# A change to a kernel

A Trainium2 kernel in raw Bass. Each change is traced through the code before it is run; then its result is given, and at the end why.

## The inputs

From the reference program:

~~~python
D_MODEL = 2048
BATCH = 1
SEQ = 512
DEPTH = 2
HEAD_DIM = 64
WA_HEADS = 12
WA_KV_HEADS = 4
WA_WIDTH = WA_HEADS * HEAD_DIM
WA_KV_WIDTH = WA_KV_HEADS * HEAD_DIM
WINDOW = 128
WA_BLOCK = 128
T5_BUCKETS = 32
T5_MAX_DIST = 128
ML_HEADS = 4
ML_HEAD_DIM = 128
ML_WIDTH = ML_HEADS * ML_HEAD_DIM
ML_CHUNK = 64
NA_HEADS = 12
NA_WIDTH = NA_HEADS * HEAD_DIM
GRID_W = 64
NA_KH_MAX = 8
NA_KW = 16
MIX_WIDTH = WA_WIDTH + ML_WIDTH + NA_WIDTH
IN_SIZES = (
    WA_WIDTH, WA_KV_WIDTH, WA_KV_WIDTH, WA_WIDTH,
    ML_WIDTH, ML_WIDTH, ML_WIDTH, ML_WIDTH, ML_WIDTH, 4 * ML_HEADS,
    NA_WIDTH, NA_WIDTH, NA_WIDTH, NA_WIDTH,
)
IN_WIDTH = sum(IN_SIZES)
DEEPNORM_ALPHA = (2 * DEPTH) ** 0.25
DEEPNORM_BETA = (8 * DEPTH) ** -0.25
LN_EPS = 1e-5
kernel_name = "hybrid_bidir_wgqa_mlstm_natten_deepnorm"
_drawn_inputs = setup_inputs
def setup_inputs(seed: int = 0) -> dict:
    key = jax.random.key(seed)
    ks = jax.random.split(key, 14)
    nrm = jax.random.normal
    f32 = jnp.float32
    x = nrm(ks[0], (BATCH, SEQ, D_MODEL), f32)
    emb_ln_g = 1.0 + 0.02 * nrm(ks[1], (D_MODEL,), f32)
    emb_ln_b = 0.02 * nrm(ks[2], (D_MODEL,), f32)
    w_in = nrm(ks[3], (DEPTH, D_MODEL, IN_WIDTH), f32) * (D_MODEL ** -0.5)
    b_in = 0.02 * nrm(ks[4], (DEPTH, IN_WIDTH), f32)
    w_out = nrm(ks[5], (DEPTH, MIX_WIDTH, D_MODEL), f32) * (MIX_WIDTH ** -0.5) * DEEPNORM_BETA
    b_out = 0.02 * nrm(ks[6], (DEPTH, D_MODEL), f32)
    ln_g = 1.0 + 0.02 * nrm(ks[7], (DEPTH, D_MODEL), f32)
    ln_b = 0.02 * nrm(ks[8], (DEPTH, D_MODEL), f32)
    t5_bias = 0.1 * nrm(ks[9], (T5_BUCKETS, WA_HEADS), f32)
    sink = 0.5 * nrm(ks[10], (DEPTH, WA_HEADS), f32)
    ml_f_bias = (jnp.linspace(3.0, 6.0, ML_HEADS, dtype=f32)[None, None, :]
                 + 0.1 * nrm(ks[11], (DEPTH, 2, ML_HEADS), f32))
    ml_norm_g = 1.0 + 0.02 * nrm(ks[12], (DEPTH, ML_WIDTH), f32)
    na_rpb = 0.1 * nrm(ks[13], (DEPTH, NA_HEADS, 2 * NA_KH_MAX - 1, 2 * NA_KW - 1), f32)
    return {"x": x, "emb_ln_g": emb_ln_g, "emb_ln_b": emb_ln_b, "w_in": w_in, "b_in": b_in,
            "w_out": w_out, "b_out": b_out, "ln_g": ln_g, "ln_b": ln_b, "t5_bias": t5_bias,
            "sink": sink, "ml_f_bias": ml_f_bias, "ml_norm_g": ml_norm_g, "na_rpb": na_rpb}
def setup_inputs(seed=0):
    import zlib
    import numpy as np
    out = dict(_drawn_inputs(seed))
    spreads = {}
    factors = {'t5_bias': 26.338, 'sink': 47.319, 'ml_norm_g': 8.0, 'na_rpb': 8.0}
    for name, (base, spread) in spreads.items():
        noise = np.random.default_rng([zlib.crc32(name.encode()), seed]).standard_normal(out[name].shape)
        drawn = base * np.exp(spread * noise) if base else spread * noise
        out[name] = __import__('jax').numpy.asarray(drawn.astype(out[name].dtype))
    for name, factor in factors.items():
        out[name] = (out[name] * factor).astype(out[name].dtype)
    return out
~~~

## The kernel

This version passes the check below. Parts that the changes do not touch are left out, as marked.

~~~python
import math
from contextlib import ExitStack
import numpy as np
import concourse.bass as bass
from concourse import mybir
F32 = mybir.dt.float32
F32R = mybir.dt.float32r
ACT = mybir.ActivationFunctionType
ALU = mybir.AluOpType
P = 128
S = 512
D = 2048
DEPTH = 2
KC = D // P
NTOK = S // P
ALPHA = (2 * DEPTH) ** 0.25
EPS = 1e-5
BIG = 1e30
T_PROJ = 62
T_OUT = 16
T_ALL = T_PROJ + T_OUT
HALVES = 2 * T_ALL
# ... lines 23 to 28 left out
UNITS = 8
NAW = 256
WAW = 384
NA_START = (0, 8, 24, 32)
NA_TABLE = (0, 1, 1, 2)
# ... lines 34 to 49 left out
def build(nc, x, wts, bcol, bout, lng, lnb, lngt, lnbt, t5, sink, fbias, mlg, rpb, c_ident, c_onehot, c_line,
          c_namask, c_diag, out, wline, nrm, grow):
    ctx = ExitStack()
    with ctx:
# ... lines 54 to 58 left out
        whi = [sb(f"whi{i}", [P, 1024], F32R) for i in range(4)]
        wlo = [sb(f"wlo{i}", [P, 1024], F32R) for i in range(4)]
        xh = sb("xh", [P, KC, S], F32R)
        xl = sb("xl", [P, KC, S], F32R)
        zy = sb("zy", [P, KC, S])
        rows = zy[:, :, :].rearrange("p (j c) s -> p j (c s)", j=NTOK)
        work = sb("work", [P, 6144])
        cb = [work[:, i * 2048:(i + 1) * 2048] for i in range(3)]
        toep = work[:, 0:768]
        bias = work[:, 768:2304]
# ... lines 69 to 73 left out
        on = work[:, 4608:5120]
# ... lines 75 to 109 left out
        stats = sb("stats", [P, 4 * 4 * 6])
        mv = sb("mv", [P, 4, 2])
        ve = sb("ve", [P, 4])
        lnv = sb("lnv", [P, 4])
        r0 = sb("r0", [P, 4])
        rt = sb("rt", [P, 4])
        rstd = sb("rstd", [P, 4])
        nmr = sb("nmr", [P, 4])
# ... lines 118 to 124 left out
        out_set = ((bS[1], bM, bP[0], bP[1]), (bS[0], bT[0], bT[1], bO))
# ... lines 126 to 128 left out
        raw_in = [sem(f"raw_in{i}") for i in range(2)]
        hi_ready = sem("hi_ready")
        lo_ready = sem("lo_ready")
        w_used = sem("w_used")
# ... lines 133 to 171 left out
        v_ln = sem("v_ln")
        v_rs = sem("v_rs")
        yh_ready = sem("yh_ready")
        yl_ready = sem("yl_ready")
        od = sem("od")
        oacc = sem("oacc")
        x_in = [sem(f"x_in{j}") for j in range(NTOK)]
        vec_in = sem("vec_in")
        ln_s = sem("ln_s")
        ln_d = sem("ln_d")
        ln_a = sem("ln_a")
# ... lines 183 to 188 left out
        fin_a = sem("fin_a")
        fin_p = sem("fin_p")
        fin_d = sem("fin_d")
# ... lines 192 to 205 left out
        FIN = 1408
# ... lines 207 to 210 left out
        def k_cols(t, j, na):
            if na:
                c0 = NA_START[j]
# ... lines 214 to 220 left out
        def _(sp):
            def weight(L, t, first=False):
                row = sp.snap((L * T_ALL + t) * P) if not isinstance(t, int) or not isinstance(L, int) else (L * T_ALL + t) * P
                if not first:
                    sp.wait_ge(lo_ready, L * HALVES + (t - 2) * 2 + 2)
                return row
            def load_weight(L, t, slot, first=False):
                row = weight(L, t, first)
                sp.dma_start(raw[slot][:, :], wts[bass.ds(row, P), :]).then_inc(raw_in[slot], 16)
            def load_rows(src, j):
                sp.dma_start(rows[:, j, :], src[j * P:(j + 1) * P, :]).then_inc(x_in[j], 16)
            def load_vector(i, src):
                sp.dma_start(cb[i], src.to_broadcast([P, D])).then_inc(vec_in, 16)
# ... lines 234 to 260 left out
            sp.dma_start(t5s[:, :], t5).then_inc(c_in, 16)
            sp.dma_start(onehot, c_onehot).then_inc(c_in, 16)
            sp.dma_start(linem, c_line).then_inc(c_in, 16)
# ... lines 264 to 270 stand in the diff
            sp.dma_start(wline, lines).then_inc(line_st, 16)
            sp.wait_ge(ready0, 1)
            with sp.Fori(0, DEPTH) as L:
# ... lines 274 to 276 left out
                sp.dma_start(gml[:, :], mlg[bass.ds(row128, P), :]).then_inc(l_in, 16)
                sp.dma_start(fb[0:4, :], fbias[bass.ds(fbo, 4), :]).then_inc(l_in, 16)
                sp.dma_start(fb[32:36, :], fbias[bass.ds(fbo + 4, 4), :]).then_inc(l_in, 16)
# ... lines 280 to 287 stand in the diff
                    load_weight(L, t, t % 2)
                sp.wait_ge(g_rows, L + 1)
                sp.dma_start(grow, gF[0:64, :]).then_inc(g_st, 16)
                with sp.Fori(0, 6) as p:
                    load_na_bias(L, p)
                    for i in range(4):
                        load_weight(L, p * 4 + (T_NA + i), i % 2)
                with sp.Fori(0, 2) as s:
                    t = T_WA
                    for b, n in enumerate((3, 3, 4)):
                        load_wa_bias(L, s, b)
                        for i in range(n):
                            load_weight(L, s * 10 + t, t % 2)
                            t += 1
                with sp.Fori(0, 3) as h:
                    load_gates(L, h)
                    for i in range(4):
                        load_weight(L, h * 4 + (T_ML + i), i % 2)
                load_gates(L, 3)
                t = T_PROJ
                for j in range(NTOK):
                    for _ in range(3 if j == 0 else 1):
                        load_weight(L, t, t % 2)
                        t += 1
                    in_dram, split = sp.to_reg(L * 64 + 64), sp.to_reg(L * 16 + (4 * j + 4))
                    sp.wait_ge(stored, in_dram)
                    sp.wait_ge(yl_ready, split)
                    load_rows(nrm, j)
# ... lines 316 to 324 stand in the diff
            for j in range(NTOK):
                sp.wait_ge(fin_p, j + 1)
                sp.dma_start(out[j * P:(j + 1) * P, FIN:D], rows[:, j, FIN:D]).then_inc(out_st, 16)
                sp.wait_ge(fin_d, j + 1)
                sp.dma_start(out[j * P:(j + 1) * P, 0:FIN], rows[:, j, 0:FIN]).then_inc(out_st, 16)
            sp.wait_ge(out_st, 128)
            sp.wait_ge(stored, 64 * DEPTH)
            sp.wait_ge(line_st, 16)
            sp.wait_ge(g_st, 16 * DEPTH)
        @block.gpsimd
        def _(pool):
# ... lines 336 to 338 left out
            def split_low(g, slot, halves=(0, 1)):
                for h in halves:
                    i = slot * 2 + h
                    pool.wait_ge(hi_ready, g * 2 + (h + 1))
                    pool.tensor_tensor(wlo[i][:, :], raw[slot][:, h * 1024:(h + 1) * 1024],
                                       whi[i][:, :].bitcast(F32), ALU.subtract).then_inc(lo_ready, 1)
            def x_low(L):
                for kc in XL_POOL:
                    i = kc // 4
                    if kc == 14:
                        split_low(L * T_ALL + 2, 0, (0,))
                    if kc % 4 == 3:
                        pool.wait_ge(xt_a, L * 4 + (i + 1))
                    else:
                        pool.wait_ge(xt_d, L * 12 + (3 * i + kc % 4 + 1))
# ... lines 354 to 371 stand in the diff
        @block.tensor
        def _(pe):
            def half(L, t, par, h, bank):
                i = par * 2 + h
                w_h = whi[i][:, :].rearrange("p (k c) -> p k c", c=P)
                w_l = wlo[i][:, :].rearrange("p (k c) -> p k c", c=P)
                for k in range(8):
                    kc = h * 8 + k
                    for n, (w, v) in enumerate(((w_h, xh), (w_h, xl), (w_l, xh))):
                        first = kc == 0 and n == 0
                        last = kc == KC - 1 and n == 2
                        if k == 0 and n == 0:
                            if first and bank is not None:
                                pe.wait_ge(evac, bank)
                            pe.wait_ge(lo_ready, L * HALVES + t * 2 + (h + 1))
                        mm = pe.matmul(bP[par][:, :], w[:, k, :], v[:, kc, :], start=first, stop=last)
                        if k == 7 and n == 2:
                            mm.then_inc(w_used, 1)
                        yield
            def feeder(L, tiles, par=0):
                def steps():
                    for i, t in enumerate(tiles):
                        for h in range(2):
                            yield from half(L, t, (i + par) % 2, h, L * EVACS + (t - 2))
                gen, total = steps(), 48 * len(tiles)
# ... lines 397 to 402 left out
            def v_transposes(na, first=bM):
                for n in range(8 if na else 4):
                    bank = first if n < 4 else bO
                    mm = pe.transpose(bank[:, (n % 4) * P:(n % 4 + 1) * P], vt[:, n * P:(n + 1) * P], ident[:, :])
                mm.then_inc(vtr, 1)
            def pair_body(L, pair, tiles, na, ev, zq, ks, b=0, vidx=None):
# ... lines 409 to 419 left out
                def turn(u):
                    pe.wait_ge(ex, u0 + (u + 1))
                    n = unit_keys(u % 4, na) // P
                    for i in range(n):
                        mm = pe.transpose(bT[u % 2][:, i * P:(i + 1) * P], prob[u % 2][:, i * P:(i + 1) * P], ident[:, :])
                    mm.then_inc(pt_done, 1)
                def values(u):
# ... lines 427 to 429 left out
                    for i in range(n):
# ... lines 431 to 434 left out
                        mm = pe.matmul(bO[:, j * P + 64 * hh:j * P + 64 * hh + 64], probT[u % 2][:, i * P:(i + 1) * P],
                                       vn[:, vi * P + c:vi * P + c + 64], start=(i == 0), stop=(i == n - 1))
                    mm.then_inc(pv, 1)
# ... lines 438 to 457 left out
                for j in range(4):
                    mm = pe.transpose(bM[:, j * P:(j + 1) * P], on[:, j * P:(j + 1) * P], ident[:, :])
                mm.then_inc(on_tr, 1)
            def ml_body(L, h, feed, ev, last=False):
                for k in range(SLOTS):
# ... lines 463 to 470 left out
                    if k < 4:
                        if k:
                            pe.wait_ge(ml_w, L * 16 + h * 4 + k)
                        for n, (w, f) in enumerate(((kh, 0), (kl, 0), (kh, 1), (kl, 1))):
                            mm = pe.matmul(bS[0][:, :], w[:, f, k * P:(k + 1) * P], qs[:, f, :], start=(n == 0), stop=(n == 3))
                        mm.then_inc(ml_s, 1)
                    if k == 0 and last:
                        next(feed)()
                    if 4 <= k <= 7:
# ... lines 480 to 486 left out
                        for i in range(j, 4):
                            o0 = sum(P * (a + 1) for a in range(i)) + j * P
                            mm = pe.matmul(ml_out(j, 1), wb[:, o0:o0 + P], vn1[:, i, :], start=(i == j), stop=(i == 3))
                        mm.then_inc(ml_pv, 1)
                        if j == 0:
                            pe.wait_ge(ml_sg, L * 4 + h + 1)
                            for i in range(4):
                                mm = pe.transpose(bS[0][:, i * P:(i + 1) * P], sgt[:, i * P:(i + 1) * P], ident[:, :])
                            mm.then_inc(ml_sgt, 1)
# ... lines 496 to 498 left out
                for j in range(4):
                    mm = pe.transpose(bS[0][:, j * P:(j + 1) * P], on[:, j * P:(j + 1) * P], ident[:, :])
                mm.then_inc(on_tr, 1)
            def out_tile(L, nb, kq):
                for h in range(2):
                    i = (kq % 2) * 2 + h
                    w_h = whi[i][:, :].rearrange("p (k c) -> p k c", k=2)
                    w_l = wlo[i][:, :].rearrange("p (k c) -> p k c", k=2)
                    for j in range(NTOK):
                        for k in range(2):
                            kc = kq * 4 + h * 2 + k
                            for n, (w, v) in enumerate(((w_h, xh), (w_h, xl), (w_l, xh))):
                                if j == 0 and k == 0 and n == 0:
                                    pe.wait_ge(lo_ready, L * HALVES + (2 * (T_PROJ + nb * 4 + kq) + h + 1))
                                    pe.wait_ge(yl_ready, L * 16 + (kc + 2))
                                if kq == 0 and h == 0 and k == 0 and n == 0 and nb >= 2:
                                    pe.wait_ge(oacc, L * 16 + ((nb - 2) * 4 + j + 1))
                                mm = pe.matmul(out_set[nb % 2][j][:, :], v[:, kc, j * P:(j + 1) * P], w[:, k, :],
                                               start=(kc == 0 and n == 0), stop=(kc == KC - 1 and n == 2))
                                if k == 1 and n == 2:
                                    if kq == 3 and h == 1:
                                        mm.then_inc(od, 1)
                                    elif j == NTOK - 1:
                                        mm.then_inc(w_used, 1)
                                yield
                if kq == 3:
                    pe.drain().then_inc(w_used, 1)
            def out_feeder(L):
                def steps():
                    for kq in range(3):
                        yield from out_tile(L, 0, kq)
                gen, total = steps(), 48 * 2 * 3 // 2
                for k in range(SLOTS):
                    def run(n=(k + 1) * total // SLOTS - k * total // SLOTS):
                        for _ in range(n):
                            next(gen)
                    yield run
# ... lines 536 to 544 stand in the diff
            pe.wait_ge(c_in, N_CONST)
            pe.matmul(bM[0:12, :], t5s[:, :], onehot, start=True, stop=True).then_inc(line_mm, 1)
            pe.wait_ge(line_sb, 1)
            with pe.Fori(0, DEPTH) as L:
                for kc in range(4):
                    x_turn(L, kc)
                for h in range(2):
                    w_h = whi[h][:, :].rearrange("p (k c) -> p k c", c=P)
                    w_l = wlo[h][:, :].rearrange("p (k c) -> p k c", c=P)
                    pe.wait_ge(lo_ready, L * HALVES + (h + 1))
                    for k in range(8):
# ... lines 556 to 560 left out
                        for n, (w, v) in enumerate(((w_h, xh), (w_h, xl), (w_l, xh))):
                            mm = pe.matmul(bM[:, :], w[:, k, :], v[:, kc, :], start=(kc == 0 and n == 0),
                                           stop=(kc == KC - 1 and n == 2))
                        if k == 7:
                            mm.then_inc(w_used, 1)
                        if kc + 4 < KC:
                            x_turn(L, kc + 4)
                pe.wait_ge(lo_ready, L * HALVES + 4)
                pe.drain().then_inc(w_used, 2)
                for t in range(2, 6):
# ... lines 571 to 573 left out
                    if t == 4:
# ... lines 575 to 577 left out
                        for n, src in enumerate((gI, gT)):
                            for j in range(4):
                                mm = pe.transpose(bM[:, n * 256 + j * 64:n * 256 + (j + 1) * 64],
                                                  src[0:64, j * P:(j + 1) * P], ident[0:64, 0:64])
                        mm.then_inc(g_tr, 1)
# ... lines 583 to 585 left out
                with pe.Fori(0, 6) as p:
                    pair_body(L, p, [p * 4 + (T_NA + i) for i in range(4)], True,
                              L * EVACS + p * 4 + 5, L * ZQ + p * 2 + ZQ_NA, L * KS + p + K_NA, vidx=L * 12 + p)
                with pe.Fori(0, 2) as s:
                    t = T_WA
                    for b, n in enumerate((3, 3, 4)):
# ... lines 592 to 595 left out
                with pe.Fori(0, 3) as h:
                    ml_body(L, h, feeder(L, [h * 4 + (T_ML + i) for i in range(4)]), L * EVACS + h * 4 + (T_ML - 1))
                ml_body(L, 3, out_feeder(L), L * EVACS + (T_ML + 12 - 1), last=True)
# ... lines 599 to 612 stand in the diff
            def take(L, t, par, kind, yi=None, oi=None, free=None):
                act.wait_ge(w_used, L * HALVES + t * 2 + 2)
                src = bP[par][:, :]
                col = bass.ds(t, 1)
                if kind == "v":
                    act.activation(vt[:, 0:S], src, ACT.Identity, bias=bc[:, col]).then_inc(evac, 1)
                elif kind == "vn":
                    for i in range(2):
                        win = bass.AP(src.tensor, offset=src.offset + NA_START[2 * i],
                                      ap=[list(src.ap[0]), [8, 2], [64, 8], [1, 32]])
                        mm = act.activation(vt[:, i * 512:(i + 1) * 512].rearrange("p (w r c) -> p w r c", w=2, r=8),
                                            win, ACT.Identity, bias=bc[:, col])
                    mm.then_inc(evac, 1)
                elif kind == "o":
                    act.activation(sg[:, bass.ds(oi, 1), :].rearrange("p a s -> p (a s)"), src, ACT.Exp,
                                   bias=bneg[:, col], scale=-1.0)
                    act.drain().then_inc(o_in, 1)
                    act.sem_inc(evac, 1)
                else:
                    if free is not None:
                        act.wait_ge(*free)
                    if kind == "z":
                        act.activation(stage, src, ACT.Exp, bias=bneg[:, col], scale=-1.0)
                        act.activation(zy[:, bass.ds(yi, 1), :].rearrange("p a s -> p (a s)"), src, ACT.Identity,
                                       bias=bc[:, col])
                    else:
                        dst = kh if kind == "k" else qs
                        for out_, p0, p1 in ((stage, 0, P), (dst[:, 0, :], 0, 64), (dst[:, 1, :], 64, P)):
# ... lines 641 to 644 left out
                            act.activation(o_, i_, ACT.Identity, bias=bc[p0:p1, col])
                    act.drain().then_inc(st_in, 1)
                    act.sem_inc(evac, 1)
# ... lines 648 to 656 left out
            def feed_slot(k, L, tiles, par=0):
                for i, c in enumerate(half_slots(len(tiles))):
                    if c == k:
                        t, kw = tiles[i // 2]
                        if i % 2 and kw:
                            take(L, t, (i // 2 + par) % 2, **kw)
                        split_high(L, t + 2, (i // 2 + par) % 2, i % 2)
# ... lines 664 to 670 stand in the diff
                        u = k - 1
                        W = unit_keys(u % 4, na)
                        act.wait_ge(pt_done, u0 + (u + 1))
# ... lines 674 to 679 stand in the diff
                        act.wait_ge(tr, u0 + (u + 1))
                        act.activation(prob[u % 2][:, 0:W], prob[u % 2][:, 0:W], ACT.Exp, bias=mneg[:, u:u + 1],
                                       scale=-1.0, accum_out=den[:, u:u + 1]).then_inc(ex, 1)
# ... lines 683 to 693 stand in the diff
            def ml_body(L, h, tiles, last=False, ks=None):
                for k in range(SLOTS):
                    if k == 11 and ks is not None:
                        finish_k(L, ks)
                    if last:
                        if k == 0:
                            act.wait_ge(w_used, L * HALVES + 2 * T_PROJ)
                        for i in Y_SLOTS.get(k, ()):
                            y_high(L, i)
                    feed_slot(k, L, tiles)
                    if k < 4:
# ... lines 705 to 710 left out
                        act.activation(wf[:, of:of + P], gdiag[0][:, i * P:(i + 1) * P], ACT.Exp, bias=ah[:, 0, i:i + 1])
                        if i < 3:
                            act.activation(wf[:, of + P:of + 512 - P * i], gbc[0][:, (i + 1) * P:512], ACT.Exp, bias=ah[:, 0, i:i + 1])
                        if i:
                            act.activation(wb[:, ob:ob + P * i], gbc[1][:, 0:P * i], ACT.Exp, bias=ah[:, 1, i:i + 1])
# ... lines 716 to 733 stand in the diff
                        act.wait_ge(x_tr, L * 16 + (kc + 1))
                        col = bass.ds(L * KC + kc, 1)
                        act.activation(xt[3], out_set[1][3][:, :], ACT.Identity, bias=lbt[:, col],
                                       scale=lgt[:, col]).then_inc(xt_a, 1)
                        act.wait_ge(xt_a, L * 4 + (i + 1))
                    else:
# ... lines 740 to 751 stand in the diff
                act.drain().then_inc(g_in, 1)
                act.sem_inc(evac, 1)
                for h in range(2):
                    split_high(L, 3, 1, h)
                kinds = (dict(kind="vn"), dict(kind="z", yi=0), dict(kind="k", free=(zq_out, L * ZQ + 1)),
                         dict(kind="qn"))
                for t, kw in enumerate(kinds, 2):
                    if t == 5:
# ... lines 760 to 762 left out
                        act.activation(emcol[:, :].rearrange("p (j d h) -> p j d h", j=4, d=2), cols[:, 1], ACT.Exp)
                        act.drain().then_inc(g_col, 1)
                    split_high(L, t + 2, t % 2, 0)
# ... lines 766 to 770 left out
                    split_high(L, t + 2, t % 2, 1)
                    if t == 2:
                        act.wait_ge(g_abs, L + 1)
                        act.activation(gT[0:64, :], gT[0:64, :], ACT.Exp, scale=-1.0).then_inc(g_e, 1)
                        act.wait_ge(g_e, L + 1)
                        act.activation(gT[0:64, :], gT[0:64, :], ACT.Ln, bias=1.0).then_inc(g_log, 1)
# ... lines 777 to 780 left out
                with act.Fori(0, 5) as p:
# ... lines 782 to 785 left out
                with act.Fori(0, 2) as s:
# ... lines 787 to 794 left out
                with act.Fori(0, 3) as h:
                    t = h * 4 + T_ML
                    ml_body(L, h, [(t, dict(kind="v"))] + zkq(t + 1, h + 13, h * 2 + ZQ_ML), ks=h + (K_ML + 1))
                ml_body(L, 3, [(T_PROJ + i, None) for i in range(3)], last=True)
# ... lines 799 to 813 stand in the diff
                dve.wait_ge(st_in, n)
                dve.tensor_scalar(stage, stage, 1e38, 1.0, ALU.min, ALU.add)
                dve.drain()
# ... lines 817 to 819 left out
                dve.tensor_tensor(z, z, stage, ALU.mult)
                dve.drain().then_inc(zq_out, 1)
            def split_k(st):
                dve.wait_ge(st_in, st)
                for g in range(2):
                    own = slice(64 * g, 64 * g + 64)
                    dve.tensor_tensor(kl[own, g, :], stage[own, :], kh[own, g, :].bitcast(F32), ALU.subtract)
                dve.drain().then_inc(k_low, 1)
            def split_q(n):
                dve.wait_ge(st_in, n)
                for g in range(2):
                    own, other = slice(64 * g, 64 * g + 64), slice(64 - 64 * g, 128 - 64 * g)
                    dve.tensor_tensor(qs[other, g, :], stage[own, :], qs[own, g, :].bitcast(F32), ALU.subtract)
                dve.drain().then_inc(zq_out, 1)
            def sigmoid_o(n, oi):
                dve.wait_ge(o_in, n)
                s_ = sg[:, bass.ds(oi, 1), :].rearrange("p a s -> p (a s)")
                dve.tensor_scalar(s_, s_, 1e38, 1.0, ALU.min, ALU.add)
                dve.drain()
                dve.reciprocal(s_, s_)
            def na_bias(hh):
                tab = toep[:, hh * 8 * NAT:(hh + 1) * 8 * NAT].rearrange("p (r w) -> p r w", r=8)
                for m, dl in enumerate(NA_DELTA):
# ... lines 843 to 847 left out
            def pair_body(L, pair, na, posts, vidx, b=0):
                u0 = dve.snap(L * (PAIRS * UNITS) + pair * UNITS)
                for k in range(SLOTS):
# ... lines 851 to 870 left out
                    if k < UNITS:
                        u, hh, j = k, k // 4, k % 4
                        W = unit_keys(j, na)
                        if na:
                            c0 = hh * 768 + NA_TABLE[j] * NAW
                            hi_, lo_ = c0 + NAW - 1, c0 - 1
                        else:
                            first = wa_blocks(j)[0] - (j - 1)
# ... lines 879 to 890 left out
                    if k == UNITS and not na:
                        dve.drain()
                        dve.tensor_tensor(tsk[:, :].rearrange("p (h j) -> p h j", h=2),
                                          mneg[:, :].rearrange("p (h j) -> p h j", h=2),
                                          nsk[:, :].unsqueeze(2).broadcast_to([P, 2, 4]), ALU.subtract)
                        dve.drain().then_inc(sk_in, 1)
                    if k == UNITS + 1:
                        dve.wait_ge(ex, u0 + UNITS)
                        if not na:
                            dve.wait_ge(sk_ex, L * 6 + pair - 5)
                            dve.tensor_tensor(den[:, :], den[:, :], esk[:, :], ALU.add)
# ... lines 902 to 904 left out
                    if k == UNITS + 2:
                        dve.wait_ge(pv, u0 + UNITS)
                        dve.tensor_tensor(on.rearrange("p (j h d) -> p j h d", j=4, h=2),
                                          bO[:, :].rearrange("p (j h d) -> p j h d", j=4, h=2),
                                          rden[:, :].rearrange("p (h j) -> p j h", h=2).unsqueeze(3).broadcast_to([P, 4, 2, 64]),
                                          ALU.mult)
# ... lines 911 to 913 left out
                if na:
                    yv = y.rearrange("p (r j c) -> p j r c", r=8, j=4)
                    src = bM[:, :].rearrange("p (j r c) -> p j r c", j=4, r=8)
                    for j in range(4):
                        dve.tensor_tensor(yv[:, j], src[:, j], yv[:, j], ALU.mult)
                else:
                    dve.tensor_tensor(y, bM[:, :], y, ALU.mult)
# ... lines 921 to 935 stand in the diff
                dve.tensor_tensor(xl[:, i, :], zy[:, i, :], xh[:, i, :].bitcast(F32), ALU.subtract).then_inc(yl_ready, 1)
            def ml_body(L, h, posts, last=False):
                for k in range(SLOTS):
                    if last:
                        for i in Y_SLOTS.get(k, ()):
                            y_low(L, i)
                    if k == 0:
# ... lines 943 to 948 left out
                        for d in range(2):
                            dve.tensor_tensor(gdiag[d].rearrange("p (j t) -> p j t", j=4),
                                              gbc[d][:, :].rearrange("p (j t) -> p j t", j=4),
                                              diag[:, d * P:(d + 1) * P].unsqueeze(1).broadcast_to([P, 4, P]), ALU.add)
# ... lines 953 to 960 left out
                    if k < 4:
# ... lines 962 to 972 left out
                        if i == 3:
                            dve.sem_inc(gb_free, 1)
# ... lines 975 to 983 left out
                dve.scalar_tensor_tensor(out=dab[:, :], in0=dn[:, :], scalar=-1.0, in1=dn[:, :], op0=ALU.mult, op1=ALU.max)
# ... lines 985 to 989 left out
                for j in range(4):
                    dve.tensor_scalar(on[:, j * P:(j + 1) * P], ml_out(j, 0)[:, 0:P], dn[:, 2 * j:2 * j + 1], None, ALU.mult)
                dve.drain()
                for j in range(4):
                    dve.scalar_tensor_tensor(out=on[:, j * P:(j + 1) * P], in0=ml_out(j, 1)[:, 0:P],
                                             scalar=dn[:, 2 * j + 1:2 * j + 2], in1=on[:, j * P:(j + 1) * P],
                                             op0=ALU.mult, op1=ALU.add)
                dve.drain()
                dve.wait_ge(ml_sgt, L * 4 + h + 1)
                dve.tensor_tensor(on, on, bS[0][:, :], ALU.mult)
                dve.drain()
                for j in range(4):
                    dve.bn_stats(stats[:, j * 6:j * 6 + 6], on[:, j * P:(j + 1) * P])
                dve.drain()
                for j in range(4):
                    dve.bn_aggr(mv[:, j, :], stats[:, j * 6:j * 6 + 6])
                dve.drain()
                dve.tensor_scalar(ve[:, :], mv[:, :, 1], EPS, None, ALU.add)
# ... lines 1008 to 1014 stand in the diff
                dve.drain().then_inc(on_ready, 1)
                dve.wait_ge(on_tr, L * 16 + h + (Y_ML + 1))
                y = zy[:, bass.ds(h + Y_ML, 1), :].rearrange("p a s -> p (a s)")
                dve.scalar_tensor_tensor(out=y, in0=bS[0][:, :], scalar=gcol[:, :], in1=y, op0=ALU.mult, op1=ALU.mult)
                dve.drain().then_inc(gated, 1)
                for f in posts.get(SLOTS, ()):
# ... lines 1021 to 1043 stand in the diff
                    dve.tensor_scalar(xt[kc % 4], out_set[1][kc % 4][:, :], lgt[:, col], lbt[:, col], ALU.mult,
                                      ALU.add).then_inc(xt_d, 1)
                def low(kc):
# ... lines 1047 to 1056 stand in the diff
                    full(4 * i + 2)
                    if 4 * i + 1 in XL_DVE:
                        low(4 * i + 1)
            for j in range(NTOK):
                if j == 3:
                    dve.wait_ge(c_in, N_CONST)
                    dve.wait_ge(line_mm, 1)
                    dve.scalar_tensor_tensor(out=lines, in0=bM[0:12, :], scalar=1 / WA_SCALE, in1=linem, op0=ALU.mult,
                                             op1=ALU.add).then_inc(line_sb, 1)
# ... lines 1066 to 1075 stand in the diff
                dve.wait_ge(m_in, 32)
                dve.wait_ge(g_in, L + 1)
                dve.tensor_copy(gF[0:32, :], graw[32:64, :])
# ... lines 1079 to 1082 left out
                dve.tensor_scalar(gF[0:64, :], gF[0:64, :], fb[:, :], None, ALU.add)
                dve.drain()
                dve.scalar_tensor_tensor(out=gT[0:64, :], in0=gF[0:64, :], scalar=-1.0, in1=gF[0:64, :], op0=ALU.mult, op1=ALU.max)
                dve.drain().then_inc(g_abs, 1)
                dve.wait_ge(g_log, L + 1)
                dve.scalar_tensor_tensor(out=gF[0:64, :], in0=gF[0:64, :], scalar=0.0, in1=gT[0:64, :], op0=ALU.min, op1=ALU.subtract)
                dve.drain()
                z0 = zcol[:, :].broadcast_to([64, S])
                dve.tensor_tensor_scan(graw[0:32, :], gF[0:32, :], z0[0:32, :], 0.0, ALU.add, ALU.add)
                dve.tensor_tensor_scan(graw[32:64, ::-1], gF[32:64, ::-1], z0[32:64, :], 0.0, ALU.add, ALU.add)
                dve.drain()
                dve.tensor_tensor(gI[0:64, :], gI[0:64, :], graw[0:64, :], ALU.subtract)
# ... lines 1095 to 1098 left out
                dve.tensor_scalar(gF[0:64, :], gF[0:64, :], -1.0, None, ALU.mult)
                dve.drain()
                dve.tensor_tensor(gT[0:64, :], gF[0:64, :], graw[0:64, :], ALU.subtract)
# ... lines 1102 to 1109 left out
                with dve.Fori(0, 2) as s:
# ... lines 1111 to 1117 left out
                with dve.Fori(0, 3) as h:
                    ml_body(L, h, posts(L * STAGED + h * 3 + ST_ML, h + 13))
                ml_body(L, 3, {}, last=True)
                y_low(L, 15)
                dve.wait_ge(vec_in, L * 48 + 48)
                dve.tensor_scalar(cb[1], cb[1], ALPHA, None, ALU.mult)
                dve.scalar_tensor_tensor(out=cb[0], in0=cb[2], scalar=ALPHA, in1=cb[0], op0=ALU.mult, op1=ALU.add)
                dve.drain()
                for j in range(NTOK):
                    dve.wait_ge(x_in[j], L * 16 + 32)
                    dve.tensor_tensor(rows[:, j, :], rows[:, j, :], cb[1], ALU.mult)
                dve.drain()
                for j in range(NTOK):
                    dve.tensor_tensor(rows[:, j, :], rows[:, j, :], cb[0], ALU.add)
                dve.drain().then_inc(res_ready, 1)
                for c in range(4):
                    for j in range(NTOK):
                        dve.wait_ge(od, L * 16 + (c * 4 + j + 1))
                        r = rows[:, j, c * 512:(c + 1) * 512]
# ... lines 1137 to 1150 stand in the diff
def tile_columns():
    cols = [None, None]
    def step(v, z, k, q, i):
# ... lines 1154 to 1165 left out
    assert len(cols) == T_PROJ
    return cols
def kernel(x, emb_ln_g, emb_ln_b, w_in, b_in, w_out, b_out, ln_g, ln_b, t5_bias, sink, ml_f_bias,
# ... lines 1169 to 1173 left out
    n_tiles = DEPTH * T_ALL + 2
    wts = np.zeros((n_tiles, P, D), f)
    bcol = np.zeros((DEPTH, P, T_PROJ), f)
# ... lines 1177 to 1227 left out
~~~

## The check

Each version is built for the chip and then run in the instruction-level simulator with its race detector on. The run must end, and the outputs must be finite and agree with the reference within bounds. A version can fail by a data race, a semaphore race, a deadlock, NaN or inf, wrong values, a read of memory that it has not written, or a refusal by the build. The simulator fills memory that was never written with NaN and refuses most reads of bytes that still belong to an earlier tile. The race detector takes semaphore waits and drains, with what follows from them, as order. Queue order serves between TensorE's matmuls and transposes, except in the row-tile case below; on another engine it does not order a compute instruction's write after an earlier compute instruction's read, whatever the distance. It also counts as data races, when nothing orders them, two engines on one PSUM bank and 32-partition quadrant, reads included; two matmuls from different row tiles of one tiling mode into one bank and quadrant; and two Pool instructions in which different Q7 cores both read or both write the same 16 partitions, the cores being counted from each operand's start partition. A wait on an engine's compute instruction covers its earlier compute instructions. Most reads of SBUF or PSUM bytes last written under another tensor's name are refused, padding included.

## Change 1, to the kernel above

~~~diff
--- before.py
+++ after.py
@@ -264,7 +264,6 @@
             for j in range(1, NTOK):
                 load_rows(x, j)
             load_weight(0, 0, 0, first=True)
-            load_weight(0, 1, 1, first=True)
             sp.dma_start(namask[:, :], c_namask).then_inc(m_in, 16)
             sp.dma_start(diag[:, :], c_diag).then_inc(m_in, 16)
             sp.wait_ge(line_sb, 1)
@@ -280,8 +279,8 @@
                 sp.dma_start(snk[:, :], sink[bass.ds(L, 1), :].to_broadcast([P, 12])).then_inc(l_in, 16)
                 for t in range(2, 4):
                     load_weight(L, t, t % 2)
-                sp.wait_ge(ln_d, L * 4 + 4)
-                sp.wait_ge(ln_a, L * 4 + 4)
+                sp.wait_ge(ln_d, L * 3 + 3)
+                sp.wait_ge(ln_a, L * 5 + 5)
                 for j in range(NTOK):
                     sp.dma_start(nrm[j * P:(j + 1) * P, :], rows[:, j, :]).then_inc(stored, 16)
                 for t in range(4, 6):
@@ -316,9 +315,10 @@
                 load_vector(1, lng[bass.ds(L, 1), :])
                 load_vector(2, lnb[bass.ds(L, 1), :])
                 load_vector(0, bout[bass.ds(L, 1), :])
-                with sp.Fori(3, 9) as i:
+                with sp.Fori(T_PROJ // 2 + 3, T_ALL // 2) as i:
                     for a in range(2):
-                        load_weight(L, i * 2 + (T_PROJ + a), a)
+                        load_weight(L, i * 2 + a, a)
+                load_weight(L, T_ALL, 0)
             sp.wait_ge(res_ready, DEPTH)
             load_vector(1, lng[DEPTH:DEPTH + 1, :])
             load_vector(2, lnb[DEPTH:DEPTH + 1, :])
@@ -354,18 +354,22 @@
                     pool.wait_ge(xh_ready, L * 16 + (kc + 1))
                     pool.tensor_tensor(xl[:, kc, :], xt[kc % 4], xh[:, kc, :].bitcast(F32), ALU.subtract).then_inc(xl_p, 1)
             split_low(0, 0)
-            split_low(1, 1)
+            pool.drain().then_inc(lo_ready, 2)
             with pool.Fori(0, DEPTH) as L:
                 x_low(L)
                 split_low(L * T_ALL + 2, 0, (1,))
                 split_low(L * T_ALL + 3, 1)
-                with pool.Fori(2, T_ALL // 2 + 1) as i:
+                with pool.Fori(2, T_ALL // 2) as i:
                     for a in range(2):
                         split_low(L * T_ALL + i * 2 + a, a)
+                split_low(L * T_ALL + T_ALL, 0)
+                pool.drain().then_inc(lo_ready, 2)
             pool.wait_ge(vec_in, 16 * (3 * DEPTH + 2))
+            pool.wait_ge(ln_a, 5 * DEPTH + 3)
             for j in range(NTOK):
                 r = rows[:, j, FIN:D]
-                pool.wait_ge(fin_a, j + 1)
+                if j == NTOK - 1:
+                    pool.wait_ge(fin_a, 1)
                 pool.tensor_tensor(r, r, cb[1][:, FIN:D], ALU.mult)
                 pool.drain()
                 pool.tensor_tensor(r, r, cb[2][:, FIN:D], ALU.add).then_inc(fin_p, 1)
@@ -536,9 +540,12 @@
                 next(gen, None)
             def x_turn(L, kc):
                 bank = out_set[1][kc % 4]
-                if kc % 4 == 0:
-                    pe.wait_ge(ln_d, L * 4 + (kc // 4 + 1))
-                    pe.wait_ge(ln_a, L * 4 + (kc // 4 + 1))
+                if kc == 0:
+                    pe.wait_ge(ln_a, L * 5 + 3)
+                if kc in (0, 1, 8):
+                    pe.wait_ge(ln_d, L * 3 + {0: 1, 1: 2, 8: 3}[kc])
+                if kc in (4, 12):
+                    pe.wait_ge(ln_a, L * 5 + {4: 4, 12: 5}[kc])
                 for j in range(NTOK):
                     mm = pe.transpose(bank[:, j * P:(j + 1) * P], rows[:, j, kc * P:(kc + 1) * P], ident[:, :])
                 mm.then_inc(x_tr, 1)
@@ -599,14 +606,27 @@
                 for _ in out_tile(L, 0, 3):
                     pass
                 for nb in range(1, 4):
-                    for kq in range(4):
+                    for kq in range(4 if nb < 3 else 2):
                         for _ in out_tile(L, nb, kq):
                             pass
+                for j in range(NTOK):
+                    for kc in range(8, KC):
+                        i, k = (kc - 8) // 2, kc % 2
+                        w_h = whi[i][:, :].rearrange("p (k c) -> p k c", k=2)
+                        w_l = wlo[i][:, :].rearrange("p (k c) -> p k c", k=2)
+                        if j == 0 and k == 0:
+                            pe.wait_ge(lo_ready, L * HALVES + (2 * (T_ALL - 2) + i + 1))
+                        for n, (w, v) in enumerate(((w_h, xh), (w_h, xl), (w_l, xh))):
+                            mm = pe.matmul(out_set[1][j][:, :], v[:, kc, j * P:(j + 1) * P], w[:, k, :],
+                                           start=False, stop=(kc == KC - 1 and n == 2))
+                    mm.then_inc(od, 1)
+                pe.drain().then_inc(w_used, 4)
         @block.scalar
         def _(act):
             def split_high(L, t, par, h, first=False):
                 if h == 0:
-                    act.wait_ge(raw_in[par], L * (8 * T_ALL) + (t - par) * 8 + 16)
+                    n = L * (8 * T_ALL) + t * 8 + 16 if par == 0 else L * (8 * T_ALL - 16) + (t - 1) * 8
+                    act.wait_ge(raw_in[par], n)
                 if not first:
                     act.wait_ge(w_used, L * HALVES + (t - 2) * 2 + (h + 1))
                 act.activation(whi[par * 2 + h][:, :], raw[par][:, h * 1024:(h + 1) * 1024], ACT.Copy).then_inc(hi_ready, 1)
@@ -664,7 +684,8 @@
             def pair_body(L, pair, tiles, na, b=0, ks=None):
                 u0 = act.snap(L * (PAIRS * UNITS) + pair * UNITS)
                 for k in range(SLOTS):
-                    feed_slot(k, L, tiles, b % 2)
+                    if not 1 <= k <= UNITS:
+                        feed_slot(k, L, tiles, b % 2)
                     if k == 9 and ks is not None:
                         finish_k(L, ks)
                     if 1 <= k <= UNITS:
@@ -674,6 +695,7 @@
                         if u >= 2:
                             act.wait_ge(pv, u0 + (u - 1))
                         act.activation(probT[u % 2][:, 0:W], bT[u % 2][:, 0:W], ACT.Copy).then_inc(ptc, 1)
+                        feed_slot(k, L, tiles, b % 2)
                     if k < UNITS:
                         u = k
                         W = unit_keys(u % 4, na)
@@ -683,11 +705,14 @@
                     if k == UNITS and not na:
                         act.wait_ge(sk_in, L * 6 + pair - 5)
                         act.activation(esk[:, :], tsk[:, :], ACT.Exp).then_inc(sk_ex, 1)
-            def rsqrt(n):
+            def rsqrt(n, c=slice(0, 4)):
                 act.wait_ge(v_in, n)
-                act.activation(lnv[:, :], ve[:, :], ACT.Ln).then_inc(v_ln, 1)
+                act.activation(lnv[:, c], ve[:, c], ACT.Ln).then_inc(v_ln, 1)
                 act.wait_ge(v_ln, n)
-                act.activation(r0[:, :], lnv[:, :], ACT.Exp, scale=-0.5).then_inc(v_rs, 1)
+                act.activation(r0[:, c], lnv[:, c], ACT.Exp, scale=-0.5).then_inc(v_rs, 1)
+            def normalise(n, j, c0=0, c1=D):
+                r = rows[:, j, c0:c1]
+                act.activation(r, r, ACT.Identity, bias=nmr[:, j:j + 1], scale=rstd[:, j:j + 1]).then_inc(ln_a, 1)
             def y_high(L, i):
                 act.wait_ge(gated, L * 16 + (i + 1))
                 act.activation(xh[:, i, :], zy[:, i, :], ACT.Copy).then_inc(yh_ready, 1)
@@ -716,18 +741,14 @@
                         act.activation(wb[:, ob + P * i:ob + P * (i + 1)], gdiag[1][:, i * P:(i + 1) * P], ACT.Exp,
                                        bias=ah[:, 1, i:i + 1]).then_inc(ml_e, 1)
                     if k == 9:
-                        rsqrt(L * 5 + h + 2)
-            def layer_norm(L):
-                rsqrt(L * 5 + 1)
-                act.wait_ge(ln_s, L + 1)
-                def normalise(c):
-                    act.activation(rows[:, 3, c * 512:(c + 1) * 512], rows[:, 3, c * 512:(c + 1) * 512], ACT.Identity,
-                                   bias=nmr[:, 3:4], scale=rstd[:, 3:4]).then_inc(ln_a, 1)
-                normalise(0)
+                        rsqrt(L * 8 + h + 5)
+            def x_split(L):
                 for kc in range(KC):
                     i = kc // 4
-                    if kc % 4 == 0 and i < 3:
-                        normalise(i + 1)
+                    if kc in (0, 6):
+                        if kc == 0:
+                            act.wait_ge(ln_s, L * 4 + 4)
+                        normalise(L, 3, 512 if kc == 0 else 1536, 1024 if kc == 0 else D)
                     if kc == 11:
                         split_high(L, 2, 0, 0)
                     if kc % 4 == 3:
@@ -740,12 +761,17 @@
                         act.wait_ge(xt_d, L * 12 + (3 * i + kc % 4 + 1))
                     act.activation(xh[:, kc, :], xt[kc % 4], ACT.Copy).then_inc(xh_ready, 1)
             act.preload_act_table_set("natural_log_exp_and_others")
-            for t in range(2):
-                for h in range(2):
-                    split_high(0, t, t, h, first=True)
+            for j in range(NTOK):
+                rsqrt(j + 1, slice(j, j + 1))
+                if j < NTOK - 1:
+                    act.wait_ge(ln_s, j + 1)
+                    normalise(0, j)
+            for h in range(2):
+                split_high(0, 0, 0, h, first=True)
+            act.drain().then_inc(hi_ready, 2)
             act.wait_ge(c_in, N_CONST)
             with act.Fori(0, DEPTH) as L:
-                layer_norm(L)
+                x_split(L)
                 split_high(L, 2, 0, 1)
                 act.wait_ge(l_ready, L + 1)
                 act.activation(graw, bM[:, :], ACT.Identity, bias=bc[:, 0:1])
@@ -799,15 +825,22 @@
                 y_high(L, 15)
                 split_high(L, T_PROJ + 5, 1, 0)
                 split_high(L, T_PROJ + 5, 1, 1)
-                with act.Fori(3, 9) as i:
+                with act.Fori(T_PROJ // 2 + 3, T_ALL // 2) as i:
                     for a in range(2):
                         for h in range(2):
-                            split_high(L, i * 2 + (T_PROJ + a), a, h)
-            rsqrt(DEPTH * 5 + 1)
-            act.wait_ge(ln_s, DEPTH + 1)
-            for j in range(NTOK):
-                act.activation(rows[:, j, FIN:D], rows[:, j, FIN:D], ACT.Identity, bias=nmr[:, j:j + 1],
-                               scale=rstd[:, j:j + 1]).then_inc(fin_a, 1)
+                            split_high(L, i * 2 + a, a, h)
+                for j in range(NTOK):
+                    if j == NTOK - 1:
+                        split_high(L, T_ALL, 0, 0)
+                    rsqrt(L * 8 + (9 + j), slice(j, j + 1))
+                    if j < NTOK - 1:
+                        act.wait_ge(ln_s, L * 4 + (5 + j))
+                        normalise(L, j)
+                split_high(L, T_ALL, 0, 1)
+                act.drain().then_inc(hi_ready, 2)
+            act.wait_ge(ln_s, DEPTH * 4 + 4)
+            r = rows[:, NTOK - 1, :]
+            act.activation(r, r, ACT.Identity, bias=nmr[:, 3:4], scale=rstd[:, 3:4]).then_inc(fin_a, 1)
         @block.vector
         def _(dve):
             def silu(n, yi):
@@ -921,15 +954,13 @@
                 dve.drain().then_inc(gated, 1)
                 for f in posts.get(SLOTS, ()):
                     f()
-            def rsqrt_finish(n):
+            def rsqrt_finish(n, c=slice(0, 4)):
                 dve.wait_ge(v_rs, n)
-                dve.tensor_tensor(rt[:, :], r0[:, :], r0[:, :], ALU.mult)
-                dve.drain()
-                dve.tensor_tensor(rt[:, :], rt[:, :], ve[:, :], ALU.mult)
-                dve.drain()
-                dve.tensor_scalar(rt[:, :], rt[:, :], -0.5, 1.5, ALU.mult, ALU.add)
-                dve.drain()
-                dve.tensor_tensor(rstd[:, :], r0[:, :], rt[:, :], ALU.mult)
+                dve.scalar_tensor_tensor(out=rt[:, c], in0=r0[:, c], scalar=-0.5, in1=r0[:, c], op0=ALU.mult, op1=ALU.mult)
+                dve.drain()
+                dve.tensor_tensor(rt[:, c], rt[:, c], ve[:, c], ALU.mult)
+                dve.drain()
+                dve.scalar_tensor_tensor(out=rstd[:, c], in0=rt[:, c], scalar=1.5, in1=r0[:, c], op0=ALU.add, op1=ALU.mult)
                 dve.drain()
             def y_low(L, i):
                 dve.wait_ge(yh_ready, L * 16 + (i + 1))
@@ -1008,7 +1039,7 @@
                 dve.drain().then_inc(v_in, 1)
                 for f in posts.get(9, ()):
                     f()
-                rsqrt_finish(L * 5 + h + 2)
+                rsqrt_finish(L * 8 + h + 5)
                 for j in range(4):
                     dve.tensor_scalar(on[:, j * P:(j + 1) * P], on[:, j * P:(j + 1) * P], mv[:, j, 0:1], rstd[:, j:j + 1],
                                       ALU.subtract, ALU.mult)
@@ -1021,23 +1052,20 @@
                     f()
             def stat(j, c):
                 dve.bn_stats(stats[:, (j * 4 + c) * 6:(j * 4 + c + 1) * 6], rows[:, j, c * 512:(c + 1) * 512])
-            def norm_scale(n):
-                dve.drain()
-                for j in range(NTOK):
-                    dve.bn_aggr(mv[:, j, :], stats[:, j * 24:(j + 1) * 24])
-                dve.drain()
-                dve.tensor_scalar(ve[:, :], mv[:, :, 1], EPS, None, ALU.add)
+            def row_scale(n, j):
+                dve.drain()
+                dve.bn_aggr(mv[:, j, :], stats[:, j * 24:(j + 1) * 24])
+                dve.drain()
+                dve.tensor_scalar(ve[:, j:j + 1], mv[:, j, 1:2], EPS, None, ALU.add)
                 dve.drain().then_inc(v_in, 1)
-                rsqrt_finish(n * 5 + 1)
-                dve.scalar_tensor_tensor(out=nmr[:, :], in0=mv[:, :, 0], scalar=-1.0, in1=rstd[:, :], op0=ALU.mult, op1=ALU.mult)
+                rsqrt_finish(n, slice(j, j + 1))
+                dve.scalar_tensor_tensor(out=nmr[:, j:j + 1], in0=mv[:, j, 0:1], scalar=-1.0, in1=rstd[:, j:j + 1],
+                                         op0=ALU.mult, op1=ALU.mult)
                 dve.drain().then_inc(ln_s, 1)
-            def layer_norm(L):
-                norm_scale(L)
-                def normalise(c):
-                    for j in range(3):
-                        r = rows[:, j, c * 512:(c + 1) * 512]
-                        last = dve.tensor_scalar(r, r, mv[:, j, 0:1], rstd[:, j:j + 1], ALU.subtract, ALU.mult)
-                    last.then_inc(ln_d, 1)
+            def x_split(L):
+                def normalise(c0, c1):
+                    r = rows[:, 3, c0:c1]
+                    dve.tensor_scalar(r, r, mv[:, 3, 0:1], rstd[:, 3:4], ALU.subtract, ALU.mult).then_inc(ln_d, 1)
                 def full(kc):
                     dve.wait_ge(x_tr, L * 16 + (kc + 1))
                     col = bass.ds(L * KC + kc, 1)
@@ -1047,10 +1075,11 @@
                     dve.wait_ge(xt_d, L * 12 + (3 * (kc // 4) + kc % 4 + 1))
                     dve.wait_ge(xh_ready, L * 16 + (kc + 1))
                     dve.tensor_tensor(xl[:, kc, :], xt[kc % 4], xh[:, kc, :].bitcast(F32), ALU.subtract).then_inc(xl_d, 1)
-                normalise(0)
+                normalise(0, P)
+                normalise(P, 512)
                 for i in range(4):
-                    if i < 3:
-                        normalise(i + 1)
+                    if i == 1:
+                        normalise(1024, 1536)
                     full(4 * i)
                     full(4 * i + 1)
                     low(4 * i)
@@ -1066,10 +1095,11 @@
                 dve.wait_ge(x_in[j], 16)
                 for c in range(4):
                     stat(j, c)
+                row_scale(j + 1, j)
             dve.sem_inc(bt_free, 1)
             dve.sem_inc(gb_free, 1)
             with dve.Fori(0, DEPTH) as L:
-                layer_norm(L)
+                x_split(L)
                 dve.wait_ge(l_in, L * 80 + 80)
                 dve.tensor_scalar(bneg[:, :], bc[:, :], -1.0, None, ALU.mult)
                 dve.drain().then_inc(l_ready, 1)
@@ -1137,14 +1167,17 @@
                         dve.tensor_tensor(r, r, out_set[c % 2][j][:, :], ALU.add)
                         dve.drain().then_inc(oacc, 1)
                         stat(j, c)
-            norm_scale(DEPTH)
+                        if c == 3:
+                            row_scale(L * 8 + (9 + j), j)
             dve.wait_ge(vec_in, 16 * (3 * DEPTH + 2))
+            dve.wait_ge(ln_a, 5 * DEPTH + 3)
             for j in range(NTOK):
                 r = rows[:, j, 0:FIN]
-                dve.scalar_tensor_tensor(out=r, in0=r, scalar=mv[:, j, 0:1], in1=cb[1][:, 0:FIN], op0=ALU.subtract, op1=ALU.mult)
-                dve.drain()
-                dve.scalar_tensor_tensor(out=r, in0=r, scalar=rstd[:, j:j + 1], in1=cb[2][:, 0:FIN], op0=ALU.mult,
-                                         op1=ALU.add).then_inc(fin_d, 1)
+                if j == NTOK - 1:
+                    dve.wait_ge(fin_a, 1)
+                dve.tensor_tensor(r, r, cb[1][:, 0:FIN], ALU.mult)
+                dve.drain()
+                dve.tensor_tensor(r, r, cb[2][:, 0:FIN], ALU.add).then_inc(fin_d, 1)
 SIZES = (768, 256, 256, 768, 512, 512, 512, 512, 512, 16, 768, 768, 768, 768)
 (WA_Q, WA_K, WA_V, WA_Z, ML_Q, ML_K, ML_V, ML_O, ML_Z, ML_IF, NA_Q, NA_K, NA_V, NA_Z) = (
     np.concatenate([[0], np.cumsum(SIZES)[:-1]]).tolist())
~~~

### Trace

1. Hunks in order.
- SP drops the tile 1 load; the nrm store waits on new ln_d/ln_a counts; weight loops end at tile 77, then tile 78.
- Pool: drain adds 2 to lo_ready in place of tile 1; the end phase waits on ln_a, and on fin_a once.
- PE: x_turn waits change; tiles 76 and 77 are consumed j-major; od and w_used move.
- ACT: raw_in formula, feed_slot position in pair_body, column slices in rsqrt, row normalise, x_split, end of layer, end phase.
- DVE: shorter rsqrt_finish, row_scale, x_split, final scaling.

2. raw_in. Slot 0 gets tile 0, then 2..78 even: 39 per layer. Slot 1 gets 3..77 odd: 38 per layer. Slot 0 waits L*624 + t*8 + 16: tile 0 gives 16, tile 78 gives 640, against 16 + 39*16 = 640. Layer 1 tile 2 gives 656, the next load. Slot 1 waits L*608 + (t-1)*8: tile 3 gives 16, tile 77 gives 608 = 38*16, layer 1 tile 3 gives 624. Every value is exact.

3. hi_ready and lo_ready. Before the loop: 2 from tile 0 plus 2 from the drain, so 4. Each layer: tiles 2..78 give 154, plus 2, so 156 = HALVES. Pool's wait for tile 78 half 0 is 157; 4 + 152 = 156 precede it, so it names the right increment. Layer 1 PE waits 157, 158 for its tile 0 (tile 78) and 160 for the dummy; pool's drain supplies 160. SP's t=78 waits lo_ready 154, the end of tile 76 on raw[0]; layer 1 t=2 waits 158, t=3 waits 160. Each semaphore is raised by one engine. Loop ends agree: Fori(34, 39) covers 68..77, after 62..67. Tile 78 of the last layer is index 156, and n_tiles is 158.

4. w_used and the last output block. Does ACT wait for something PE cannot reach? Through tile 75 (nb=3, kq=1) w_used is 152. `split_high` of tile 77 half 1 needs (75)*2+2 = 152, so both last tiles are made before the j-major loop. In that loop, kc 8..15 gives i = 0..3, k = kc%2, the same buffers as kq*4 + h*2 + k. lo_ready waits are 152+1..152+4: tiles 76 and 77. Accumulation continues with `start=False`, one bank per j. `mm.then_inc(od, 1)` gives four increments in j order, as DVE's c*4+j+1 expects. The drain adds 4: 156. ACT's tile 78 needs 153 and 154, both after PE's last matmul, and nothing in that PE loop waits on ACT beyond tile 77. No cycle.

5. DVE reads bank j while PE writes bank j+1. `out_set[1]` is bS[1], bM, bP[0], bP[1], four banks, and the od increment sits on each j's last matmul. The PSUM page of the Trainium skill has collisions per bank and quadrant, so these do not meet.

6. rsqrt counts. Initial rows use 1..4, the heads L*8+5..8, output rows L*8+9..12; layer 1 heads use 13..16 and rows 17..20. DVE raises v_in once for each, ACT raises v_ln and v_rs once. ln_s is 4 initially, then 8 and 12; ACT's waits L*4+5+j, L*4+4 and DEPTH*4+4 = 12 match.

7. Is a scratch column overwritten too early? ve[:, c] is written by DVE after its wait on v_rs for the previous n, which covers ACT's Ln. lnv and r0 are rewritten by ACT after v_in n, which DVE raises only after that v_rs and later drains. rstd and nmr of column j are read by ACT for row j; row_scale j+1 writes another column. Before the first head rewrites rstd[:, 3], DVE's xh_ready waits in `low` (up to kc 13) cover ACT's normalise at kc 6. The short Newton form (-0.5*r0*r0*ve + 1.5)*r0 equals the old one, with a drain between dependents. `mv[:, j, 1:2]` and the rest are [P,1] and drained before use. This closes.

8. ln_a and ln_d. ln_a: 3 before the loop, then per layer 2 in x_split and 3 at the end: L*5+3, +4, +5, final 13. ln_d: 3 per layer. Row 3 is covered: DVE 0:128, 128:512, 1024:1536; ACT 512:1024, 1536:2048. PE gates kc 0, 1, 4, 8, 12 at exactly those boundaries. The store waits L*3+3 and L*5+5, which means all of the rows.

9. Does x_turn of layer 1 overwrite banks DVE still reads? kc 0 waits ln_d L*3+1, raised after every DVE add and drain of the last block, and ln_a covers rows 0..2. Circularity: x_turn(12) at PE kc=8 follows the matmul needing xh[8], which ACT makes after its kc 6 normalise. x_turn(8) at PE kc=4 needs DVE's third normalise, placed before full(4). x_turn(4) needs ACT's normalise at kc 0, which needs only ln_s. Progress holds.

10. Row order at the layer end. DVE row j waits v_rs; ACT is at rsqrt(j) by then, blocked only by ln_s of j-1, which DVE has already given. At j=3 ACT first waits w_used 153, which PE reaches alone. ACT writes row j after ln_s, which follows the statistics; DVE is on other rows.

11. feed_slot move. The slot order becomes pt_done wait, probT copy, feed, exp. Can pt_done of u=k-1 need feed_slot(k)? It needs ex(k-1), issued in ACT's slot k-1 after that slot's feed. PE's own feed in slot k needs splits and evacuations two tiles earlier, several slots back by `half_slots` pacing. PE's slot body is partly left out, so its exact order is not visible; the printed waits give no cycle. The probT reuse keeps its pv wait, and for u<2 pt_done covers PE's earlier matmuls.

12. End phase. ACT, Pool and DVE: rows 0..2 after ln_a 13, row 3 after fin_a 1, raised by ACT over the whole row after ln_s 12. cb[1] and cb[2] come after vec_in 128. Pool takes FIN:D, DVE 0:FIN, disjoint, each with a drain between its two steps. The normalised value times lng plus lnb is the same function as before.

13. Weighing. All counters close exactly, scratch columns are ordered, and no cycle appears in the printed lines. The riskiest new access is ACT's normalise of row j, in place, while DVE works on the next row; `act.wait_ge(ln_s, L * 4 + (5 + j))` closes it. The residual doubt is the left-out part of PE's pair_body. A pass is forecast.

Verdict before the run: it passes the check (chance of passing: 86 in 100).

### Result

The version passed the check.

## Why change 1 passed

A near version failed with a semaphore race:

~~~text
SemaphoreRace: Pool (I-886) waits for semaphore $102 hi_ready >= 1, which can be met by Activation (I-4323) (incremented it to 1) and also by Activation (I-4325) (incremented it to 4): on hardware the wait may pass after either.
~~~

From that version to this one:

~~~diff
--- before.py
+++ after.py
@@ -769,5 +769,5 @@
             for h in range(2):
                 split_high(0, 0, 0, h, first=True)
-            act.sem_inc(hi_ready, 2)
+            act.drain().then_inc(hi_ready, 2)
             act.wait_ge(c_in, N_CONST)
             with act.Fori(0, DEPTH) as L:
@@ -838,5 +838,5 @@
                         normalise(L, j)
                 split_high(L, T_ALL, 0, 1)
-                act.sem_inc(hi_ready, 2)
+                act.drain().then_inc(hi_ready, 2)
             act.wait_ge(ln_s, DEPTH * 4 + 4)
             r = rows[:, NTOK - 1, :]
~~~

The place most likely to break is the replacement of tile 1's two `hi_ready` increments by a bare +2. Pool's `split_low(0, 0)` waits `hi_ready` 1 and 2, which must mean that ACT has finished `whi[0]` and `whi[1]`.

In the near version `act.sem_inc(hi_ready, 2)` followed those two splits. The message names increments to 1 and to 4. By the code's counts of 1, 2 and 4, I-4323 is the first split and I-4325 the `sem_inc`. Its +2 is not held behind the activations, so it can satisfy the wait for 1 before `whi[0]` is written.

`act.drain().then_inc(hi_ready, 2)` makes the +2 follow both activations, so the counts go 1, 2, 4 in that order. The second drain does the same after tile 78's `split_high(L, T_ALL, 0, 1)`, where 157 and 158 precede 160. A failure from that place alone is not run.

The deciding rule is in the message. The Trainium skill's PSUM page agrees: an increment by a sequencer-only instruction does not show that earlier engine work is complete, whereas one on a drain does. Pool's `pool.drain().then_inc(lo_ready, 2)` has the same form.

On a chip. No chip run of this version is shown, and a pass in the simulator leaves that open.

The trace in hindsight. The forecast was right, but the real risk was closed only by count. Step 3 counts `hi_ready` correctly (4, 156, 157) and adds "Each semaphore is raised by one engine." That is true, but it does not order a +2 after ACT's unfinished splits; the drain does, and the step counts the drain's 2 without saying that it orders.

Step 4 is false in "both last tiles are made before the j-major loop". `w_used` 152 rises only on tile 75's last matmul, so tile 77's half 1 follows it, and PE waits `lo_ready` 156 inside the loop at j = 0, i = 3. Its finding of no cycle stands. Step 5 names the wrong banks: `out_set[1]` is `(bS[0], bT[0], bT[1], bO)`, and the four that it lists are `out_set[0]`. Its conclusion stands, since each j still has a PSUM tensor of its own.

Step 11 rests on left-out lines of PE's `pair_body` and on `half_slots`; the pass settles that doubt for the simulator.

To carry over. When increments from engine instructions are replaced by a bare addition to the same semaphore, check that the addition is ordered after the increments that the earlier waits count, as on a drain, or after those waits themselves, since a right total and a single incrementing engine do not order it.
